# A change to a kernel

A Trainium2 kernel in Tile. Each change is traced through the code before it is run; then its result is given, and at the end why.

## The inputs

From the reference program:

~~~python
D_MODEL = 2048
BATCH = 1
SEQ = 256
DEPTH = 1
GRID_W = 64
EPS = 1e-6
ROPE_THETA = 10000.0
DA_HEADS = 4
DA_HEAD_DIM = 128
DA_WIDTH = DA_HEADS * 2 * DA_HEAD_DIM
Q_BLOCK = 128
NA_HEADS = 8
NA_HEAD_DIM = 128
NA_WIDTH = NA_HEADS * NA_HEAD_DIM
NA_KH_MAX = 8
NA_KW = 16
D_FF = 4 * D_MODEL
N_BRANCHES = 2
IN_SPLITS = [DA_WIDTH, DA_WIDTH, DA_WIDTH, NA_WIDTH, NA_WIDTH, NA_WIDTH, N_BRANCHES * D_MODEL]
IN_COLS = sum(IN_SPLITS)
PE_DIM = 256
MIX_WIDTH = D_MODEL
ML_WIDTH = MIX_WIDTH // 2
ML_HEADS = 4
ML_DV = ML_WIDTH // ML_HEADS
ML_DQK = ML_DV // 2
ML_QK = ML_HEADS * ML_DQK
ML_CONV = 4
ML_CHUNK = 64
HG_WIDTH = MIX_WIDTH - ML_WIDTH
HG_EXPAND = 128
HG_HEADS = HG_WIDTH // HG_EXPAND
HG_DV = HG_WIDTH // HG_HEADS
HG_FDIM = HG_HEADS * HG_EXPAND
HG_CHUNK = 64
SPLIT_SIZES = (ML_QK, ML_QK, ML_WIDTH, ML_WIDTH, ML_WIDTH, ML_HEADS, ML_HEADS,
               HG_FDIM, HG_FDIM, HG_WIDTH, HG_WIDTH)
IN_COLS_2 = sum(SPLIT_SIZES)
_drawn_inputs = setup_inputs
def setup_inputs(seed=0):
    out = dict(first_inputs(seed))
    for name, value in second_inputs(seed + 1).items():
        if name != "x":
            out[name + "_2"] = value
    return out
def setup_inputs(seed=0):
    import zlib
    import numpy as np
    out = dict(_drawn_inputs(seed))
    spreads = {}
    factors = {'na_rpb': 3.279,
     'conv_b_2': 8.0,
     'ml_b_i_2': 64.0,
     'ml_norm_w_2': 8.0,
     'hg_lb_2': 3.043,
     'hg_norm_w_2': 5.051,
     'pe_norm_w_2': 40.51}
    for name, (base, spread) in spreads.items():
        noise = np.random.default_rng([zlib.crc32(name.encode()), seed]).standard_normal(out[name].shape)
        drawn = base * np.exp(spread * noise) if base else spread * noise
        out[name] = __import__('jax').numpy.asarray(drawn.astype(out[name].dtype))
    for name, factor in factors.items():
        out[name] = (out[name] * factor).astype(out[name].dtype)
    return out
~~~

## The kernel

This version passes the check below.

~~~python
import math
from contextlib import ExitStack
import numpy as np
import concourse.bass as bass
import concourse.tile as tile
from concourse import mybir
F32 = mybir.dt.float32
F32R = mybir.dt.float32r
I8 = mybir.dt.int8
I32 = mybir.dt.int32
AF = mybir.ActivationFunctionType
ALU = mybir.AluOpType
AX = mybir.AxisListType
P = 128
T = 256
D = 2048
EPS = 1e-6
SCALE = 128.0 ** -0.5
LAMBDA_INIT = 0.8 - 0.6 * math.exp(0.0)
NEG = -1e30
C_MIX, C_MLP, C_N2, C_PE = 0, 16, 32, 48
C_SUB, C_LAM, C_CW, C_CB, C_LB, C_BIF = 64, 66, 70, 102, 110, 126
C_ML = 134
NCOL = 150
K_ID, K_ONE = 0, 128
NCONST = 256
K_WIN, K_ROPE = 0, 64
NCONST_A = 64 + 2 * T
K_U, K_TRI = 0, 128
NCONST_C = 384
class Acts:
    def __init__(self):
        self.tiles = []
    def both(self, kt):
        return self.tiles[kt // 2][:, kt % 2, :, :].rearrange("p s t -> p (s t)")
    def hi(self, kt, t=None):
        x = self.tiles[kt // 2][:, kt % 2, 0, :]
        return x if t is None else x[:, t * P : (t + 1) * P]
    def lo(self, kt, t=None):
        x = self.tiles[kt // 2][:, kt % 2, 1, :]
        return x if t is None else x[:, t * P : (t + 1) * P]
def body(nc, tc, a, tap=lambda n, x: None):
    with ExitStack() as ctx:
        _body(ctx, nc, tc, a, tap)
def _body(ctx, nc, tc, a, tap):
    V, S, G, TE = nc.vector, nc.scalar, nc.gpsimd, nc.tensor
    def pool(name, bufs=1, psum=False, stack=ctx):
        kw = {"space": bass.MemoryType.PSUM} if psum else {}
        return stack.enter_context(tc.tile_pool(name=name, bufs=bufs, **kw))
    cpool = pool("const")
    rawp = pool("raw", 3)
    wp = pool("wsplit", 4)
    actp = pool("act", 16)
    mmp = pool("mm", 4, True)
    tpp = pool("tp", 2, True)
    atp = pool("at", 2, True)
    uid = [0]
    def nm(s):
        uid[0] += 1
        return f"{s}_{uid[0]}"
    def ps_mm():
        return mmp.tile([P, 512], F32, tag="mm", name=nm("mm"))
    def ps_tp():
        return tpp.tile([P, 512], F32, tag="tp", name=nm("tp"))
    def ps_at():
        return atp.tile([P, 512], F32, tag="at", name=nm("at"))
    def act2():
        return actp.tile([P, 2, 2, T], F32R, tag="act", name=nm("act"))
    last_copy = [None]
    def split_w(r):
        wh = wp.tile([P, 1024], F32R, tag="wh", name=nm("wh"))
        wl = wp.tile([P, 1024], F32R, tag="wl", name=nm("wl"))
        last_copy[0] = S.activation(wh, r, AF.Copy)
        V.tensor_tensor(wl, r, wh.bitcast(F32), ALU.subtract)
        return wh, wl
    def load_unit(src):
        raw = rawp.tile([P, 2048], F32, tag="raw", name=nm("raw"))
        nc.sync.dma_start(raw, src)
        parts = []
        for h in range(2):
            parts.append(split_w(raw[:, h * 1024 : (h + 1) * 1024]))
        return parts
    pending = []
    behind_units = []
    def flush():
        while pending:
            pending.pop(0)()
    def panel(src, acts, nunits, lead=1, after=None):
        ps = [ps_mm(), ps_mm()]
        nk = nunits * 4
        def step(t, kt, parts):
            k = kt % 4
            wh, wl = (w[:, (k % 2) * 512 : (k % 2 + 1) * 512] for w in parts[k // 2])
            h, l = acts.hi(kt, t), acts.lo(kt, t)
            TE.matmul(ps[t], h, wh, start=(kt == 0), stop=False)
            TE.matmul(ps[t], h, wl, start=False, stop=False)
            TE.matmul(ps[t], l, wh, start=False, stop=(kt == nk - 1))
        last = []
        for u in range(nunits):
            with tc.issue_after(after.ins) if u == 0 and after is not None else ExitStack():
                parts = load_unit(src[u])
            if u >= nunits - lead:
                last.append((u, parts))
                continue
            for kt in range(4 * u, 4 * u + 4):
                for t in range(2):
                    step(t, kt, parts)
            if u == 1:
                flush()
            for _ in range(2):
                if behind_units:
                    behind_units.pop(0)()
        for t in range(2):
            for u, parts in last:
                for kt in range(4 * u, 4 * u + 4):
                    step(t, kt, parts)
        return ps
    def chunk_mm(ps, parts, acts, nk, w0=0):
        def wide(kt):
            i = w0 + kt
            w = parts[i // 8][0][:, (i % 8) * P : (i % 8 + 1) * P]
            TE.matmul(ps, w, acts.both(kt), start=(kt == 0), stop=(kt == nk - 1))
        def narrow(kt):
            i = w0 + kt
            w = parts[i // 8][1][:, (i % 8) * P : (i % 8 + 1) * P]
            TE.matmul(ps[:, 0:T], w, acts.hi(kt), start=False, stop=False)
        half = nk // 2
        for kt in range(half):
            wide(kt)
        for kt in range(nk):
            narrow(kt)
        for kt in range(half, nk):
            wide(kt)
    def chunk(src, acts):
        parts = load_unit(src)
        ps = ps_mm()
        chunk_mm(ps, parts, acts, 16)
        flush()
        return ps
    def chunk_pair(src_a, src_b, acts, after):
        with tc.issue_after(after.ins):
            parts = [load_unit(src_a), load_unit(src_b)]
        ps = [ps_mm(), ps_mm()]
        def both(kt, part):
            for i in range(2):
                w = parts[i][kt // 8][part][:, (kt % 8) * P : (kt % 8 + 1) * P]
                if part == 0:
                    TE.matmul(ps[i], w, acts.both(kt), start=(kt == 0), stop=(kt == 15))
                else:
                    TE.matmul(ps[i][:, 0:T], w, acts.hi(kt), start=False, stop=False)
        for kt in range(15):
            both(kt, 0)
            if kt >= 4:
                both(kt - 4, 1)
        for kt in range(11, 16):
            both(kt, 1)
        both(15, 0)
        return ps
    def halves(out, ps, lo):
        with tc.high_priority():
            S.activation(lo, ps[:, T : 2 * T], AF.Copy)
            V.tensor_tensor(out, ps[:, 0:T], lo, ALU.add)
    cst = cpool.tile([P, NCONST], F32, name="cst")
    cols = cpool.tile([P, NCOL], F32, name="cols")
    eps = cpool.tile([P, 1], F32, name="eps")
    one1 = cpool.tile([P, 1], F32, name="one1")
    V.memset(eps, EPS)
    V.memset(one1, 1.0)
    ident = cst[:, K_ID : K_ID + P]
    ones = cst[:, K_ONE : K_ONE + P]
    def col(i):
        return cols[:, i : i + 1]
    small_n = [0]
    def small(w):
        return cpool.tile([P, w], F32, name=nm("s"))
    def rstd(ss, n, dim):
        sd = small(n)
        S.activation(sd, ss, AF.Sqrt, bias=eps, scale=1.0 / dim)
        r = small(n)
        V.reciprocal(r, sd)
        return r
    def load_sqrt(after):
        S.activation(small(1), after, AF.Sqrt)
    def split(acts, kt, src, colscale=None):
        n = src.shape[1]
        if kt // 2 == len(acts.tiles):
            acts.tiles.append(act2())
        tl = acts.tiles[kt // 2]
        if colscale is None:
            h, l = (tl[:, kt % 2 : kt % 2 + n, s, :] for s in range(2))
            last = S.activation(h, src, AF.Copy)
            V.tensor_tensor(l, src, h.bitcast(F32), ALU.subtract)
        else:
            for i in range(n):
                h, l = acts.hi(kt + i), acts.lo(kt + i)
                last = S.activation(h, src[:, i, :], AF.Copy, scale=colscale(kt + i))
                V.scalar_tensor_tensor(l, src[:, i, :], colscale(kt + i), h.bitcast(F32), ALU.mult, ALU.subtract)
        return last
    def split_T(acts, kt0, n, src, colscale=None, wide=False):
        for k in range(0, n, 2):
            tp = (ps_at if wide and k % 4 else ps_tp)().rearrange("p (k t) -> p k t", t=T)
            for i in range(2):
                for t in range(2):
                    TE.transpose(tp[:, i, t * P : (t + 1) * P], src(t)[:, (k + i) * P : (k + i + 1) * P], ident)
            last = split(acts, kt0 + k, tp, colscale)
        return last
    def row_of(r, dst, dg):
        ps = ps_tp()
        for t in range(2):
            V.tensor_scalar(dg[:, t * P : (t + 1) * P], ident, r[:, t : t + 1], None, ALU.mult)
        for t in range(2):
            TE.matmul(ps[:, t * P : (t + 1) * P], ones, dg[:, t * P : (t + 1) * P], start=True, stop=True)
        S.activation(dst, ps[:, 0:T], AF.Copy)
    def sumsq(src, accum, junk, scale=1.0):
        S.activation(junk, src, AF.Square, scale=scale, accum_out=accum)
    xn = Acts()
    stackA = ExitStack()
    gA = pool("gA", 12, stack=stackA)
    tA = pool("tA", 1, stack=stackA)
    def g4A(shape, dt=F32):
        return gA.tile(shape, dt, tag="g4", name=nm("g4"))
    def z2(shape=(P, 512), tag="z", bufs=3, p=None):
        return (p or tA).tile(list(shape), F32, tag=tag, name=nm(tag), bufs=bufs)
    def later(tile_, src, after):
        G.tensor_copy(tile_[0:1, 0:1], after)
        nc.gpsimd.dma_start(tile_, src)
    cols0 = tA.tile([P, 16], F32, name="cols0")
    nc.gpsimd.dma_start(cols0, a["cols"][:, C_MIX : C_MIX + 16])
    S.activation(small(1), one1, AF.Copy)
    xts, raws = [], []
    for g in range(8):
        if g % 2 == 0:
            xts.append(g4A([P, 4, T]))
            raws.append(rawp.tile([P, 2048], F32, tag="raw", name=nm("raw")))
        n = 2 if g == 0 else 1
        for j in range(n):
            k0, k1 = 2 * g + 2 * j // n, 2 * g + 2 * (j + 1) // n
            nc.sync.dma_start(xts[-1][:, k0 % 4 : k0 % 4 + k1 - k0, :], a["xT"][:, k0:k1, :])
            sl = slice(j * 1024 // n, (j + 1) * 1024 // n)
            nc.sync.dma_start(raws[-1][:, g % 2 * 1024 : (g % 2 + 1) * 1024][:, sl], a["w_0"][g][:, sl])
    warm = ps_at()
    zero = tA.tile([P, 512], F32, name="zero", tag="junk", bufs=1)
    V.memset(zero, 0.0)
    for i in range(2):
        TE.matmul(warm, zero[:, 0:P], zero, start=True, stop=True)
    first = [ps_mm() for _ in range(3)] + [ps_at()]
    for g in range(8):
        xn.tiles.append(act2())
        raw = raws[g // 2][:, g % 2 * 1024 : (g % 2 + 1) * 1024]
        wh = wp.tile([P, 1024], F32R, tag="wh", name=nm("wh"))
        wl = wp.tile([P, 1024], F32R, tag="wl", name=nm("wl"))
        n = 2 if g == 0 else 1
        for j in range(2):
            kt = 2 * g + j
            c, h, x = cols0[:, kt : kt + 1], xn.hi(kt), xts[g // 2][:, kt % 4, :]
            S.activation(h, x, AF.Copy, scale=c)
            V.scalar_tensor_tensor(xn.lo(kt), x, c, h.bitcast(F32), ALU.mult, ALU.subtract)
            if j < n:
                sl = slice(j * 1024 // n, (j + 1) * 1024 // n)
                S.activation(wh[:, sl], raw[:, sl], AF.Copy)
                V.tensor_tensor(wl[:, sl], raw[:, sl], wh[:, sl].bitcast(F32), ALU.subtract)
        def mm(j, c, part):
            kt = 2 * g + j
            sl = slice((4 * j + c) * P, (4 * j + c + 1) * P)
            if part == 0:
                TE.matmul(first[c], wh[:, sl], xn.both(kt), start=(kt == 0), stop=(kt == 15))
            else:
                TE.matmul(first[c][:, 0:T], wl[:, sl], xn.hi(kt), start=False, stop=False)
        if g < 7:
            for j in range(2):
                for part in range(2):
                    for c in range(4):
                        mm(j, c, part)
        else:
            for c in range(4):
                for j, part in ((0, 0), (0, 1), (1, 1), (1, 0)):
                    mm(j, c, part)
        if g == 1:
            there = xn.hi(2 * g)[0:1, 0:1].bitcast(F32)
            cstA = tA.tile([P, NCONST_A], F32, name="cstA")
            later(cstA, a["constsA"], there)
    rope_q = cstA[:, K_ROPE : K_ROPE + 2 * T].rearrange("p (s t) -> p s t", t=T)
    def rope_chunk(ps, dst, tabs):
        z, sw, lo = (z2([P, T], "z") for _ in range(3))
        halves(z, ps, lo)
        for i in range(2):
            S.activation(sw[64 * i : 64 * i + 64], z[64 - 64 * i : 128 - 64 * i], AF.Copy)
        G.tensor_tensor(sw, sw, tabs[:, 1, :], ALU.mult)
        V.tensor_tensor(z, z, tabs[:, 0, :], ALU.mult)
        V.tensor_tensor(dst, z, sw, ALU.add)
    w_q = a["w_q"]
    qaT = [g4A([P, 4, T]) for _ in range(2)]
    ss1 = small(8)
    for c in range(8):
        rope_chunk(first[c] if c < 4 else chunk(w_q[c - 4], xn), qaT[c // 4][:, c % 4, :], rope_q)
        if c == 0:
            later(cols, a["cols"], qaT[0][0:1, 0, 0:1])
            later(cst, a["consts"], qaT[0][0:1, 0, 0:1])
        if c >= 4:
            i = c - 4
            xp = g4A([P, 2, 512])
            G.tensor_copy(xp[0:1, 0, 0:1], qaT[0][0:1, i, 0:1])
            nc.sync.dma_start(xp, a["x"][:, :, i * 512 : (i + 1) * 512])
            with tc.issue_after(last_copy[0].ins):
                for t in range(2):
                    sumsq(xp[:, t, :], ss1[:, t * 4 + i : t * 4 + i + 1], z2([P, 512], "junk", 1))
    ss1r = small(2)
    V.tensor_reduce(ss1r, ss1.rearrange("p (t i) -> p t i", i=4), AX.X, ALU.add)
    r1 = rstd(ss1r, 2, D)
    r1s = small(2)
    V.tensor_scalar(r1s, r1, SCALE, None, ALU.mult)
    w_k = [chunk(w_q[4 + c], xn) for c in range(3)]
    r1row = tA.tile([P, T], F32, name="r1row")
    row_of(r1, r1row, z2([P, 512], "junk", 1))
    rope_k = tA.tile([P, 2, T], F32, name="rope_k")
    G.tensor_tensor(rope_k, rope_q, r1row.unsqueeze(1).to_broadcast([P, 2, T]), ALU.mult)
    lam_pr = small(2)
    V.tensor_tensor(lam_pr, cols[:, C_LAM : C_LAM + 2], cols[:, C_LAM + 2 : C_LAM + 4], ALU.mult)
    lam_ps = ps_at()
    TE.matmul(lam_ps[:, 0:2], ones, lam_pr, start=True, stop=True)
    lam_e = small(2)
    S.activation(lam_e, lam_ps[:, 0:2], AF.Exp)
    neglam = small(1)
    V.tensor_scalar(neglam, lam_e[:, 1:2], lam_e[:, 0:1], LAMBDA_INIT, ALU.subtract, ALU.subtract)
    def v_panels(src, acts, r, alloc, after=None):
        vt = [alloc([P, 1024]) for _ in range(2)]
        for p in range(2):
            ps = panel(src[p], acts, 4, 1, after if p == 0 else None)
            for t in range(2):
                S.activation(vt[t][:, p * 512 : (p + 1) * 512], ps[t], AF.Copy, scale=r[:, t : t + 1])
        return vt
    kaT = [g4A([P, 4, T]) for _ in range(2)]
    for c in range(8):
        rope_chunk(w_k[c] if c < 3 else chunk(w_q[4 + c], xn), kaT[c // 4][:, c % 4, :], rope_k)
    w_v = a["w_v"]
    va = v_panels(w_v[0:2], xn, r1, g4A)
    oa = Acts()
    ss_a = small(8)
    o_raw = [g4A([P, 2, 2, T]) for _ in range(2)]
    for h in range(4):
        pT_ps = ps_tp().rearrange("p (k t) -> p k t", t=T)
        for q in range(2):
            sc = ps_at().rearrange("p (c k) -> p c k", k=T)
            for c in range(2):
                i = (2 * h + c) % 4
                TE.matmul(sc[:, c, :], qaT[h // 2][:, i, q * P : (q + 1) * P], kaT[h // 2][:, i, :], start=True, stop=True)
            nmx = small(2)
            V.tensor_reduce(nmx, sc, AX.X, ALU.max, negate=True)
            V.tensor_scalar(nmx, nmx, r1s[:, q : q + 1], None, ALU.mult)
            e = z2([P, 2, T], "e", 2)
            sm = small(2)
            for c in range(2):
                S.activation(e[:, c, :], sc[:, c, :], AF.Exp, bias=nmx[:, c : c + 1], scale=r1s[:, q : q + 1], accum_out=sm[:, c : c + 1])
            rs = small(2)
            V.reciprocal(rs, sm)
            c1 = small(1)
            V.tensor_tensor(c1, rs[:, 1:2], neglam, ALU.mult)
            V.tensor_scalar(e[:, 0, :], e[:, 0, :], rs[:, 0:1], None, ALU.mult)
            pr = z2([P, T], "p", 2)
            V.scalar_tensor_tensor(pr, e[:, 1, :], c1, e[:, 0, :], ALU.mult, ALU.add)
            for k in range(2):
                TE.transpose(pT_ps[:, k, q * P : (q + 1) * P], pr[:, k * P : (k + 1) * P], ident)
        pT = z2([P, 2, T], "pT", 2)
        S.activation(pT, pT_ps, AF.Copy)
        o_ps = ps_at().rearrange("p (q v) -> p q v", v=T)
        for q in range(2):
            for k in range(2):
                TE.matmul(o_ps[:, q, :], pT[:, k, q * P : (q + 1) * P], va[k][:, h * T : (h + 1) * T], start=(k == 0), stop=(k == 1))
        S.activation(o_raw[h // 2][:, h % 2, :, :], o_ps, AF.Copy)
        for q in range(2):
            sumsq(o_raw[h // 2][:, h % 2, q, :], ss_a[:, 2 * h + q : 2 * h + q + 1], z2([P, T], "p", 2))
    rs_a = rstd(ss_a, 8, T)
    for h in range(4):
        on_t = []
        for q in range(2):
            z = z2([P, T], "p", 2)
            V.tensor_scalar(z, o_raw[h // 2][:, h % 2, q, :], rs_a[:, 2 * h + q : 2 * h + q + 1], 1.0 - LAMBDA_INIT, ALU.mult, ALU.mult)
            on_t.append(z)
        split_T(oa, 2 * h, 2, lambda t: on_t[t], lambda kt: col(C_SUB + kt % 2))
    qnT = [g4A([P, 4, T]) for _ in range(2)]
    knT = [g4A([P, 4, T]) for _ in range(2)]
    for c in range(8):
        halves(qnT[c // 4][:, c % 4, :], chunk(w_q[12 + c], xn), z2([P, T], "z"))
    for c in range(8):
        d = knT[c // 4][:, c % 4, :]
        halves(d, chunk(w_q[20 + c], xn), z2([P, T], "z"))
        G.tensor_tensor(d, d, r1row, ALU.mult)
    vn = v_panels(w_v[2:4], xn, r1, g4A)
    on = Acts()
    win = cstA[:, K_WIN : K_WIN + 64]
    for h in range(8):
        bias = tA.tile([P, 6, 64], F32, tag="bias", name=nm("bias"), bufs=4)
        G.tensor_copy(bias[0:1, 0, 0:1], qaT[1][0:1, 3, 0:1])
        nc.gpsimd.dma_start(bias, a["rpb"][:, 6 * h : 6 * h + 6, :])
        G.tensor_tensor(bias, bias, win.unsqueeze(1).to_broadcast([P, 6, 64]), ALU.add)
        sc = ps_at().rearrange("p (q k) -> p q k", k=T)
        for q in range(2):
            TE.matmul(sc[:, q, :], qnT[h // 4][:, h % 4, q * P : (q + 1) * P], knT[h // 4][:, h % 4, :], start=True, stop=True)
        s2 = z2([P, 2, T], "e", 2)
        for q in range(2):
            u0 = 2 - 2 * q
            V.scalar_tensor_tensor(
                s2[:, q, :], sc[:, q, :], r1s[:, q : q + 1], bias[:, u0 : u0 + 4, :].rearrange("p u c -> p (u c)"),
                ALU.mult, ALU.add,
            )
        nmx = small(2)
        V.tensor_reduce(nmx, s2, AX.X, ALU.max, negate=True)
        sm = small(2)
        for q in range(2):
            S.activation(s2[:, q, :], s2[:, q, :], AF.Exp, bias=nmx[:, q : q + 1], accum_out=sm[:, q : q + 1])
        rs = small(2)
        V.reciprocal(rs, sm)
        pT_ps = ps_tp().rearrange("p (k t) -> p k t", t=T)
        for q in range(2):
            V.tensor_scalar(s2[:, q, :], s2[:, q, :], rs[:, q : q + 1], None, ALU.mult)
            for k in range(2):
                TE.transpose(pT_ps[:, k, q * P : (q + 1) * P], s2[:, q, k * P : (k + 1) * P], ident)
        pT = z2([P, 2, T], "pT", 2)
        S.activation(pT, pT_ps, AF.Copy)
        o_ps = ps_at()[:, 0:T]
        for k in range(2):
            TE.matmul(o_ps, vn[k][:, h * P : (h + 1) * P], pT[:, k, :], start=(k == 0), stop=(k == 1))
        split(on, h, o_ps.unsqueeze(1))
    gates = [g4A([P, 4, T]) for _ in range(8)]
    for c in range(32):
        g = gates[c // 4][:, c % 4, :]
        halves(g, chunk(w_q[28 + c], xn), z2([P, T], "z"))
        G.tensor_tensor(g, g, r1row, ALU.mult)
        if c % 4 == 3:
            S.activation(gates[c // 4], gates[c // 4], AF.Sigmoid)
    mixed = Acts()
    for c in range(16):
        parts = load_unit(a["w_br"][c])
        ps = [ps_mm(), ps_mm()]
        for b, acts in enumerate((oa, on)):
            g = gates[4 * b + c // 4][:, c % 4, :]
            z, lo = z2([P, T], "zm", 4), z2([P, T], "z")
            chunk_mm(ps[b], parts, acts, 8, 8 * b)
            halves(z, ps[b], lo)
            G.tensor_tensor(g, g, z, ALU.mult)
        ga, gb = gates[c // 4][:, c % 4, :], gates[4 + c // 4][:, c % 4, :]
        V.tensor_tensor(ga, ga, gb, ALU.add)
        split(mixed, c, ga.unsqueeze(1))
    stackA.close()
    resp = pool("res")
    ee = [resp.tile([P, D], F32, name=f"ee{t}") for t in range(2)]
    res = [resp.tile([P, D], F32, name=f"res{t}") for t in range(2)]
    stackB = ExitStack()
    accp = pool("acc", 1, stack=stackB)
    tB = pool("tB", 1, stack=stackB)
    wrow = accp.tile([P, D], F32, name="wrow")
    yw = [accp.tile([P, D], F32, name=f"yw{t}") for t in range(2)]
    for t in range(2):
        nc.gpsimd.dma_start(res[t], a["x"][:, t, :])
    nc.gpsimd.dma_start(wrow, a["rows"][0:1, 0:D].to_broadcast([P, D]))
    pT = accp.tile([P, 2, T], F32, name="pT")
    nc.gpsimd.dma_start(pT, a["pT"])
    pa = Acts()
    pa.tiles.append(accp.tile([P, 2, 2, T], F32R, name="pa"))
    split(pa, 0, pT)
    def embed(u, parts):
        for c in range(2):
            ps = [ps_mm(), ps_mm()]
            for k in range(2):
                wh, wl = (w[:, c * 512 : (c + 1) * 512] for w in parts[k])
                for t in range(2):
                    h, l = pa.hi(k, t), pa.lo(k, t)
                    TE.matmul(ps[t], h, wh, start=(k == 0), stop=False)
                    TE.matmul(ps[t], h, wl, start=False, stop=False)
                    TE.matmul(ps[t], l, wh, start=False, stop=(k == 1))
            for t in range(2):
                o = (2 * u + c) * 512
                S.activation(ee[t][:, o : o + 512], ps[t], AF.Copy)
    def sum_rstd(ss, t, more=None):
        s2 = small(1)
        V.tensor_reduce(s2, ss[:, 4 * t : 4 * t + 4], AX.X, ALU.add)
        r = rstd(s2, 1, D)
        if more is not None:
            V.tensor_tensor(r, r, more[:, t : t + 1], ALU.mult)
        return r
    def post_norm(acts, cbase, r):
        first = None
        with tc.high_priority():
            for p in range(4):
                sl = slice(p * 512, (p + 1) * 512)
                for t in range(2):
                    update = V.scalar_tensor_tensor(res[t][:, sl], yw[t][:, sl], r[t], res[t][:, sl], ALU.mult, ALU.add)
                first = update if p == 0 else first
        last = None
        with tc.high_priority():
            for p in range(4):
                sl = slice(p * 512, (p + 1) * 512)
                last = split_T(acts, 4 * p, 4, lambda t: res[t][:, sl], lambda kt: col(cbase + kt), True)
        return first, last
    def next_rstd(out, junk):
        ssn = small(8)
        for p in range(4):
            sl = slice(p * 512, (p + 1) * 512)
            with tc.issue_after(last_copy[0].ins):
                for t in range(2):
                    sumsq(res[t][:, sl], ssn[:, t * 4 + p : t * 4 + p + 1], junk())
            yield
        s2n, sd = small(2), small(2)
        V.tensor_reduce(s2n, ssn.rearrange("p (t i) -> p t i", i=4), AX.X, ALU.add)
        S.activation(sd, s2n, AF.Sqrt, bias=eps, scale=1.0 / D)
        V.reciprocal(out, sd)
        yield
    ss_y = small(8)
    ry = []
    for p in range(4):
        sl = slice(p * 512, (p + 1) * 512)
        ps = panel(a["w_out"][p], mixed, 4, 2 if p == 3 else 1)
        for t in range(2):
            if p == 3:
                load_sqrt(ss_y[:, t * 4 + 2 : t * 4 + 3])
            with tc.high_priority() if p == 3 else ExitStack():
                sumsq(ps[t], ss_y[:, t * 4 + p : t * 4 + p + 1], z2([P, 512], "junk", 1, tB))
                V.tensor_tensor(yw[t][:, sl], ps[t], wrow[:, sl], ALU.mult)
                if p == 3:
                    ry.append(sum_rstd(ss_y, t))
    parts = load_unit(a["w_pe"][0])
    h2 = Acts()
    first, last = post_norm(h2, C_MLP, ry)
    embed(0, parts)
    up_first = chunk_pair(a["w_up"][0], a["w_up"][1], h2, first)
    r2 = small(2)
    r2_steps = next_rstd(r2, lambda: z2([P, 512], "junk", 1, tB))
    nc.gpsimd.dma_start(wrow, a["rows"][0:1, D : 2 * D].to_broadcast([P, D]))
    r2q = small(2)
    ss_d = small(8)
    rd = []
    for qt in range(4):
        u = Acts()
        for c in range(16):
            ps = up_first[c] if qt == 0 and c < 2 else chunk(a["w_up"][16 * qt + c], h2)
            if qt == 0 and 4 <= c < 9:
                next(r2_steps)
                if c == 8:
                    V.tensor_tensor(r2q, r2, r2, ALU.mult)
            z, lo = z2([P, T], "zu", 4, tB), z2([P, T], "z", 3, tB)
            halves(z, ps, lo)
            V.scalar_tensor_tensor(z, z, 0.0, z, ALU.max, ALU.mult)
            split(u, c, z.unsqueeze(1))
        for p in range(4):
            sl = slice(p * 512, (p + 1) * 512)
            ps = panel(a["w_down"][qt * 4 + p], u, 4, 2 if qt == 3 and p == 3 else 1)
            for t in range(2):
                end = qt == 3 and p == 3
                if end:
                    load_sqrt(ss_d[:, t * 4 + 2 : t * 4 + 3])
                with tc.high_priority() if end else ExitStack():
                    if qt == 0:
                        S.activation(yw[t][:, sl], ps[t], AF.Copy)
                    else:
                        V.tensor_tensor(yw[t][:, sl], yw[t][:, sl], ps[t], ALU.add)
                    if qt == 3:
                        sumsq(yw[t][:, sl], ss_d[:, t * 4 + p : t * 4 + p + 1], z2([P, 512], "junk", 1, tB), r2q[:, t : t + 1])
                    if end:
                        rd.append(sum_rstd(ss_d, t, r2q))
                    if qt == 3:
                        (V if end else G).tensor_tensor(yw[t][:, sl], yw[t][:, sl], wrow[:, sl], ALU.mult)
    parts = load_unit(a["w_pe"][1])
    u2 = Acts()
    first, last = post_norm(u2, C_N2, rd)
    embed(1, parts)
    stackB.close()
    stackC = ExitStack()
    gC = pool("gC", 7, stack=stackC)
    tC = pool("tC", 1, stack=stackC)
    def g4C(shape, dt=F32):
        return gC.tile(shape, dt, tag="g4", name=nm("g4"))
    def zC(shape=(P, 512), tag="z", bufs=2):
        return tC.tile(list(shape), F32, tag=tag, name=nm(tag), bufs=bufs)
    w_in2 = a["w_in2"]
    cstC = tC.tile([P, NCONST_C], F32, name="cstC")
    nc.gpsimd.dma_start(cstC, a["constsC"])
    lmask = tC.tile([P, 8, P], I8, name="lmask")
    lmask4 = g4C([P, 8, P], I32)
    gw = small(128)
    later(gw, a["w_if"], res[0][0:1, 0:1])
    nc.gpsimd.dma_start(lmask4, a["lmask"])
    G.tensor_copy(lmask, lmask4)
    lmax = small(8)
    V.tensor_tensor(lmax, cols[:, C_LB : C_LB + 8], cols[:, C_LB + 8 : C_LB + 16], ALU.max)
    le = small(16)
    for i in range(2):
        V.tensor_tensor(le[:, 8 * i : 8 * i + 8], cols[:, C_LB + 8 * i : C_LB + 8 * i + 8], lmax, ALU.subtract)
    S.activation(le, le, AF.Exp)
    lb, omlb = small(8), small(8)
    lsum = small(8)
    V.tensor_tensor(lsum, le[:, 0:8], le[:, 8:16], ALU.add)
    V.reciprocal(lsum, lsum)
    V.tensor_tensor(lb, le[:, 0:8], lsum, ALU.mult)
    V.tensor_scalar(omlb, lb, -1.0, 1.0, ALU.mult, ALU.add)
    gwp = tC.tile([P, 256], F32R, name="gwp")
    w_q2 = a["w_q2"]
    r3 = small(2)
    r3_steps = next_rstd(r3, zC)
    for i in range(5):
        behind_units.append(lambda: next(r3_steps))
    hi_v = v_panels(w_in2[0:2], u2, r3, lambda s: actp.tile(s, F32, tag="act", name=nm("hi")), first)
    r3row = tC.tile([P, T], F32, name="r3row")
    row_of(r3, r3row, zC())
    o_hg = []
    ss_h = small(16)
    def hgrn_group(g):
        f, kk, q = g4C([P, 4, T]), g4C([P, 4, T]), g4C([P, 4, T])
        for i in range(4):
            h = 4 * g + i
            z = zC([P, T], "zf", 2)
            halves(z, chunk(w_q2[8 * g + i], u2), zC([P, T], "zl", 1))
            G.tensor_tensor(z, z, r3row, ALU.mult)
            S.activation(f[:, i, :], z, AF.Sigmoid)
            S.activation(kk[:, i, :], z, AF.Sigmoid, scale=-1.0)
            V.tensor_scalar(f[:, i, :], f[:, i, :], omlb[:, h : h + 1], lb[:, h : h + 1], ALU.mult, ALU.add)
            V.tensor_scalar(kk[:, i, :], kk[:, i, :], omlb[:, h : h + 1], None, ALU.mult)
        for i in range(4):
            halves(q[:, i, :], chunk(w_q2[8 * g + 4 + i], u2), zC([P, T], "zl", 1))
        A = tC.tile([P, 3, 4, P], F32, tag="A", name=nm("A"), bufs=1)
        G.memset(A[:, 0:2], 0.0)
        def level(l):
            for blk in range(2):
                b0 = blk * P
                ps = ps_at().rearrange("p (h t) -> p h t", t=P)
                if l == 6:
                    for h in range(4):
                        TE.matmul(ps[0:64, h, 64:P], kk[:, h, b0 : b0 + 64], q[:, h, b0 + 64 : b0 + P], start=True, stop=True)
                    V.tensor_copy(A[0:64, blk, :, 64:P], ps[0:64, :, 64:P])
                    continue
                if l == 7:
                    for h in range(4):
                        TE.matmul(ps[:, h, :], kk[:, h, b0 : b0 + P], q[:, h, b0 : b0 + P], start=True, stop=True)
                    V.copy_predicated(A[:, blk], lmask[:, l, :].unsqueeze(1).to_broadcast([P, 4, P]), ps)
                    continue
                b = 1 << l
                n = 64 // b
                def later_half(x):
                    return x.rearrange("p (n two b) -> p n two b", two=2, b=b)[:, :, 1, :]
                ps = ps.rearrange("p h t -> p (h t)")[:, 0:T].rearrange("p (h n b) -> p h n b", h=4, b=b)
                for h in range(4):
                    TE.matmul(ps[:, h], kk[:, h, b0 : b0 + P], later_half(q[:, h, b0 : b0 + P]), start=True, stop=True)
                V.copy_predicated(
                    A[:, blk].rearrange("p h (n two b) -> p h n two b", two=2, b=b)[:, :, :, 1, :],
                    later_half(lmask[:, l, :]).unsqueeze(1).to_broadcast([P, 4, n, b]),
                    ps,
                )
        level(7)
        V.tensor_tensor(q, q, f, ALU.mult)
        tot = f.rearrange("p h t -> p (h t)")
        for l in range(7):
            b = 1 << l
            n = 1024 // (2 * b)
            level(l)
            qv = q.rearrange("p h t -> p (h t)").rearrange("p (n two b) -> p n two b", two=2, b=b)
            kv = kk.rearrange("p h t -> p (h t)").rearrange("p (n two b) -> p n two b", two=2, b=b)
            tv = tot.rearrange("p (n two) -> p n two", two=2)
            tl = tv[:, :, 0:1].to_broadcast([P, n, b])
            tr = tv[:, :, 1:2].to_broadcast([P, n, b])
            V.tensor_tensor(qv[:, :, 1, :], qv[:, :, 1, :], tl, ALU.mult)
            V.tensor_tensor(kv[:, :, 0, :], kv[:, :, 0, :], tr, ALU.mult)
            if l < 6:
                nt = zC([P, 512 >> (l % 2)], f"tot{l % 2}", 1)[:, 0:n]
                V.tensor_tensor(nt, tv[:, :, 0], tv[:, :, 1], ALU.mult)
                tot = nt
        ps = ps_at().rearrange("p (h t) -> p h t", t=P)
        for h in range(4):
            TE.matmul(ps[:, h, :], kk[:, h, 0:P], q[:, h, P:T], start=True, stop=True)
        S.activation(A[:, 2], ps, AF.Copy)
        o = g4C([P, 2, 512])
        for t in range(2):
            ps = ps_at()
            for h in range(4):
                hs = slice((4 * g + h) * P, (4 * g + h + 1) * P)
                po = ps[:, h * P : (h + 1) * P]
                if t == 0:
                    TE.matmul(po, A[:, 0, h, :], hi_v[0][:, hs], start=True, stop=True)
                else:
                    TE.matmul(po, A[:, 2, h, :], hi_v[0][:, hs], start=True, stop=False)
                    TE.matmul(po, A[:, 1, h, :], hi_v[1][:, hs], start=False, stop=True)
            S.activation(o[:, t, :], ps, AF.Copy, scale=r3[:, t : t + 1])
            sq = zC()
            G.tensor_tensor(sq, o[:, t, :], o[:, t, :], ALU.mult)
            V.tensor_reduce(
                ss_h[:, t * 8 + 4 * g : t * 8 + 4 * g + 4], sq.rearrange("p (h v) -> p h v", v=P), AX.X, ALU.add
            )
        o_hg.append(o)
    hgrn_group(0)
    hgrn_group(1)
    cq = [g4C([P, 4, T]) for _ in range(2)]
    for p in range(2):
        cin = g4C([P, 4, T + 3])
        G.memset(cin[:, :, 0:3], 0.0)
        for i in range(4):
            c = 4 * p + i
            z = zC([P, T], "zf", 2)
            halves(z, chunk(w_q2[16 + c], u2), zC([P, T], "zl", 1))
            V.tensor_tensor(cin[:, i, 3 : 3 + T], z, r3row, ALU.mult)
            d = cq[p][:, i, :]
            S.activation(d, cin[:, i, 0:T], AF.Identity, bias=col(C_CB + c), scale=col(C_CW + c * 4))
            for k in range(1, 4):
                V.scalar_tensor_tensor(d, cin[:, i, k : k + T], col(C_CW + c * 4 + k), d, ALU.mult, ALU.add)
        for i in range(2):
            sg = zC()
            dv = cq[p][:, 2 * i : 2 * i + 2, :].rearrange("p h t -> p (h t)")
            S.activation(sg, dv, AF.Sigmoid)
            G.tensor_tensor(dv, dv, sg, ALU.mult)
    qT, kT = cq
    gw4 = gw.rearrange("p (b c) -> p b c", c=32)
    gh, gl = (gwp.rearrange("p (b s c) -> p b s c", s=2, c=32)[:, :, i, :] for i in range(2))
    S.activation(gh, gw4, AF.Copy)
    V.tensor_tensor(gl, gw4, gh.bitcast(F32), ALU.subtract)
    fold = small(8)[0:40]
    V.tensor_tensor(fold, ident[0:40, 0:8], ident[0:40, 32:40], ALU.add)
    gps = ps_at()
    gate = tC.tile([P, 2, 8], F32, name="gate")
    for kt in range(16):
        c0 = kt // 4 * 64 + kt % 4 * 8
        TE.matmul(gps[0:40, :], gwp[:, c0 : c0 + 40], u2.both(kt), start=(kt == 0), stop=(kt == 15))
    grow = actp.tile([P, 1024], F32, tag="act", name=nm("grow"))[0:40, 0:512]
    with tc.high_priority():
        S.activation(grow, gps[0:40, :], AF.Copy)
    def s8():
        return small(8).rearrange("p (t h) -> p t h", h=4)
    fpre = gate[:, :, 4:8]
    ipre = gate[:, :, 0:4]
    ab, lf, mn, Bc, aj, fl = (s8() for _ in range(6))
    mrows_all = g4C([P, 2 * (P + T) + T])
    mrows = mrows_all[0:4]
    mrow_all = mrows_all[:, 2 * (P + T) :]
    G.memset(mrow_all, 0.0)
    rows = [mrows[:, i * (P + T) : (i + 1) * (P + T)] for i in range(2)]
    mrow = mrows[:, 2 * (P + T) :]
    for i in range(2):
        G.memset(rows[i][:, 0:P], -3.0e38)
    def log_f():
        gtp = ps_tp()
        for t in range(2):
            o = gtp[:, t * 8 : t * 8 + 8]
            for i in range(2):
                TE.matmul(o, grow[:, i * T + t * P : i * T + (t + 1) * P], fold, start=(i == 0), stop=(i == 1))
        for t in range(2):
            o = gtp[:, t * 8 : t * 8 + 8]
            V.scalar_tensor_tensor(gate[:, t, :], o, r3[:, t : t + 1], cols[:, C_BIF : C_BIF + 8], ALU.mult, ALU.add)
        S.activation(ab, fpre, AF.Abs)
        S.activation(ab, ab, AF.Exp, scale=-1.0)
        S.activation(ab, ab, AF.Ln, bias=one1)
        V.tensor_scalar(mn, fpre, 0.0, None, ALU.min)
        V.tensor_tensor(lf, mn, ab, ALU.subtract)
    def sums_f():
        Bp = ps_at()
        U = cstC[:, K_U : K_U + P]
        TE.matmul(Bp[:, 0:4], U, lf[:, 0, :], start=True, stop=True)
        TE.matmul(Bp[:, 4:8], ones, lf[:, 0, :], start=True, stop=False)
        TE.matmul(Bp[:, 4:8], U, lf[:, 1, :], start=False, stop=True)
        V.tensor_copy(Bc, Bp[:, 0:8].rearrange("p (t h) -> p t h", h=4))
        V.tensor_tensor(aj, ipre, Bc, ALU.subtract)
        rp = ps_at()
        for t in range(2):
            TE.transpose(rp[0:4, t * P : (t + 1) * P], aj[:, t, :], ident)
        V.tensor_copy(rows[0][:, P:], rp[0:4, 0:T])
        for i in range(8):
            s = 1 << i
            src, dst = rows[i % 2], rows[(i + 1) % 2]
            V.tensor_tensor(dst[:, P:], src[:, P:], src[:, P - s : P + T - s], ALU.max)
        V.tensor_scalar(mrow, rows[0][:, P:], 0.0, None, ALU.max)
    vx = [g4C([P, 4, 257]) for _ in range(2)]
    for t in range(2):
        G.memset(vx[t][:, :, 256:257], 1.0)
    for p in range(2):
        pending.append((log_f, sums_f)[p])
        ps = panel(w_in2[2 + p], u2, 4)
        for t in range(2):
            S.activation(
                vx[t][:, 2 * p : 2 * p + 2, 0:256], ps[t].rearrange("p (h v) -> p h v", v=256), AF.Copy,
                scale=r3[:, t : t + 1],
            )
    num = [actp.tile([P, 1024], F32, tag="act", name=nm("num")) for _ in range(2)]
    dm, ss_m = s8(), s8()
    tri2 = cstC[:, K_TRI : K_TRI + T]
    for h in range(4):
        mb = ps_tp()[:, 0:T]
        TE.matmul(mb, ident[:, h : h + 1].to_broadcast([P, P]), mrow_all, start=True, stop=True)
        sp = ps_at()
        TE.matmul(sp[:, 0:T], kT[:, h, 0:P], qT[:, h, :], start=True, stop=True)
        TE.matmul(sp[:, T : T + P], kT[:, h, P:T], qT[:, h, P:T], start=True, stop=True)
        e = zC()
        V.tensor_tensor(e[:, 0:T], tri2, mb, ALU.subtract)
        V.tensor_tensor(e[:, T : T + P], tri2[:, 0:P], mb[:, P:T], ALU.subtract)
        S.activation(e[:, 0:T], e[:, 0:T], AF.Exp, bias=aj[:, 0, h : h + 1])
        S.activation(e[:, T : T + P], e[:, T : T + P], AF.Exp, bias=aj[:, 1, h : h + 1])
        V.scalar_tensor_tensor(e[:, 0 : T + P], sp[:, 0 : T + P], SCALE, e[:, 0 : T + P], ALU.mult, ALU.mult)
        for t in range(2):
            np_ = ps_at()[:, 0:257]
            if t == 0:
                TE.matmul(np_, e[:, 0:P], vx[0][:, h, :], start=True, stop=True)
            else:
                TE.matmul(np_, e[:, P:T], vx[0][:, h, :], start=True, stop=False)
                TE.matmul(np_, e[:, T : T + P], vx[1][:, h, :], start=False, stop=True)
            S.activation(num[t][:, h * 256 : (h + 1) * 256], np_[:, 0:256], AF.Copy)
            S.activation(dm[:, t, h : h + 1], np_[:, 256:257], AF.Abs)
            sumsq(num[t][:, h * 256 : (h + 1) * 256], ss_m[:, t, h : h + 1], zC([P, 256], "zl", 1))
    mp = ps_at()
    for t in range(2):
        TE.transpose(mp[:, t * 4 : t * 4 + 4], mrow[:, t * P : (t + 1) * P], ident[0:4, 0:4])
    V.tensor_tensor(fl, mp[:, 0:8].rearrange("p (t h) -> p t h", h=4), Bc, ALU.add)
    S.activation(fl, fl, AF.Exp, scale=-1.0)
    V.tensor_tensor(dm, dm, fl, ALU.max)
    V.tensor_tensor(dm, dm, dm, ALU.mult)
    V.tensor_scalar(dm, dm, EPS * 256.0, None, ALU.mult)
    V.tensor_tensor(ss_m, ss_m, dm, ALU.add)
    sd = s8()
    S.activation(sd, ss_m, AF.Sqrt, scale=1.0 / 256.0)
    rm = s8()
    V.reciprocal(rm, sd)
    rh = rstd(ss_h, 16, P)
    y = Acts()
    so = [actp.tile([P, 1024], F32, tag="act", name=nm("so")) for _ in range(2)]
    for p in range(2):
        ps = panel(w_in2[4 + p], u2, 4)
        sl = slice(p * 512, (p + 1) * 512)
        for t in range(2):
            S.activation(so[t][:, sl], ps[t], AF.Sigmoid, scale=r3[:, t : t + 1])
    for p in range(2):
        ps = panel(w_in2[6 + p], u2, 4)
        sl = slice(p * 512, (p + 1) * 512)
        for t in range(2):
            sz = zC()
            S.activation(sz, ps[t], AF.Sigmoid, scale=r3[:, t : t + 1])
            V.scalar_tensor_tensor(sz, ps[t], r3[:, t : t + 1], sz, ALU.mult, ALU.mult)
            G.tensor_tensor(so[t][:, sl], so[t][:, sl], sz, ALU.mult)
            for h in (2 * p, 2 * p + 1):
                hs = slice(h * 256, (h + 1) * 256)
                V.scalar_tensor_tensor(so[t][:, hs], num[t][:, hs], rm[:, t, h : h + 1], so[t][:, hs], ALU.mult, ALU.mult)
        pending.append(lambda p=p, sl=sl: split_T(y, 4 * p, 4, lambda t: so[t][:, sl], lambda kt: col(C_ML + kt)))
    for g in range(2):
        o = o_hg[g]
        for t in range(2):
            ov = o[:, t, :].rearrange("p (h v) -> p h v", v=P)
            rb = rh[:, t * 8 + 4 * g : t * 8 + 4 * g + 4].unsqueeze(2).to_broadcast([P, 4, P])
            G.tensor_tensor(ov, ov, rb, ALU.mult)
    for p in range(2):
        ps = panel(w_in2[8 + p], u2, 4)
        o = o_hg[p]
        for t in range(2):
            sg = zC()
            S.activation(sg, ps[t], AF.Sigmoid, scale=r3[:, t : t + 1])
            V.scalar_tensor_tensor(sg, ps[t], r3[:, t : t + 1], sg, ALU.mult, ALU.mult)
            V.tensor_tensor(o[:, t, :], o[:, t, :], sg, ALU.mult)
        pending.append(lambda p=p, o=o: split_T(y, 8 + 4 * p, 4, lambda t: o[:, t, :], lambda kt: col(C_ML + kt)))
    flush()
    stackC.close()
    stackD = ExitStack()
    eD = pool("eD", 1, stack=stackD)
    tD = pool("tD", 1, stack=stackD)
    wfin = eD.tile([P, D], F32, name="wfin")
    nc.gpsimd.dma_start(wfin, a["rows"][0:1, 2 * D : 3 * D].to_broadcast([P, D]))
    h3 = Acts()
    ss4 = small(8)
    for p in range(4):
        sl = slice(p * 512, (p + 1) * 512)
        ps = panel(a["w_out2"][p], y, 4)
        for t in range(2):
            V.tensor_tensor(res[t][:, sl], res[t][:, sl], ps[t], ALU.add)
        pending.append(lambda p=p, sl=sl: split_T(h3, 4 * p, 4, lambda t: res[t][:, sl], lambda kt: col(C_PE + kt)))
        for t in range(2):
            sumsq(res[t][:, sl], ss4[:, t * 4 + p : t * 4 + p + 1], z2([P, 512], "junk", 1, tD))
    s24 = small(2)
    V.tensor_reduce(s24, ss4.rearrange("p (t i) -> p t i", i=4), AX.X, ALU.add)
    r4 = rstd(s24, 2, D)
    flush()
    ss5 = small(16)
    def gate_in(p, t, i, ps):
        sl = slice(p * 512 + i * T, p * 512 + (i + 1) * T)
        g = z2([P, T], p=tD, tag="g", bufs=6)
        S.activation(g, ps[:, i * T : (i + 1) * T], AF.Sigmoid, scale=r4[:, t : t + 1])
        if p == 3 and i == 1:
            load_sqrt(g[:, 0:1])
        gated = z2([P, T], p=tD, tag="g", bufs=6)
        V.tensor_tensor(gated, g, ee[t][:, sl], ALU.mult)
        V.tensor_tensor(res[t][:, sl], res[t][:, sl], gated, ALU.add)
        sumsq(res[t][:, sl], ss5[:, t * 8 + 2 * p + i : t * 8 + 2 * p + i + 1], z2([P, T], "junk", 1, tD))
        if not (p == 3 and t == 1):
            G.tensor_tensor(res[t][:, sl], res[t][:, sl], wfin[:, sl], ALU.mult)
    def finish(t):
        s25 = small(1)
        V.tensor_reduce(s25, ss5[:, t * 8 : t * 8 + 8], AX.X, ALU.add)
        r5 = rstd(s25, 1, D)
        if t == 0:
            S.activation(small(1), r5, AF.Sigmoid)
        sl = [slice(p * 512, (p + 1) * 512) for p in range(4)]
        out = a["out"][:, t, :]
        if t == 0:
            for p in range(4):
                V.tensor_scalar(res[t][:, sl[p]], res[t][:, sl[p]], r5, None, ALU.mult)
            nc.sync.dma_start(out, res[t])
        else:
            for p in range(2):
                S.activation(res[t][:, sl[p]], res[t][:, sl[p]], AF.Copy, scale=r5)
                nc.scalar.dma_start(out[:, sl[p]], res[t][:, sl[p]])
            V.tensor_scalar(res[t][:, sl[2]], res[t][:, sl[2]], r5, None, ALU.mult)
            nc.sync.dma_start(out[:, sl[2]], res[t][:, sl[2]])
            V.scalar_tensor_tensor(res[t][:, sl[3]], res[t][:, sl[3]], r5, wfin[:, sl[3]], ALU.mult, ALU.mult)
            nc.sync.dma_start(out[:, sl[3]], res[t][:, sl[3]])
    for p in range(4):
        ps = panel(a["w_pg"][p], h3, 4, 2 if p == 3 else 1)
        for t in range(2):
            for i in range(2):
                gate_in(p, t, i, ps[t])
            if p == 3:
                finish(t)
    stackD.close()
def _pack(w, kper=4, cols=512):
    k, c = w.shape
    w = w.reshape(k // (P * kper), kper, P, c // cols, cols).transpose(3, 0, 2, 1, 4)
    return np.ascontiguousarray(w).reshape(c // cols, k // (P * kper), P, kper * cols)
def _packc(w):
    k, c = w.shape
    w = w.reshape(k // P, P, c // P, P).transpose(2, 1, 0, 3)
    return np.ascontiguousarray(w).reshape(c // P, P, k)
def _consts():
    f = np.float32
    j = np.arange(P)[:, None]
    t = np.arange(P)[None, :]
    c = np.zeros((P, NCONST), f)
    c[:, K_ID : K_ID + P] = np.eye(P)
    c[:, K_ONE : K_ONE + P] = 1.0
    ca = np.zeros((P, NCONST_A), f)
    q = np.arange(P)[:, None] % 64
    k = np.arange(64)[None, :]
    start = np.clip(q - 8, 0, 48)
    ca[:, K_WIN : K_WIN + 64] = np.where((k >= start) & (k < start + 16), 0.0, NEG)
    inv = f(1.0) / (f(10000.0) ** (np.arange(0, 128, 2, dtype=f) / f(128)))
    ang = np.arange(T, dtype=f)[:, None] * inv[None, :].astype(f)
    ca[:, K_ROPE : K_ROPE + T] = np.tile(np.cos(ang).T, (2, 1))
    ca[:, K_ROPE + T : K_ROPE + 2 * T] = np.concatenate([-np.sin(ang).T, np.sin(ang).T])
    cc = np.zeros((P, NCONST_C), f)
    cc[:, K_U : K_U + P] = j <= t
    cc[:, K_TRI : K_TRI + P] = np.where(j > t, NEG, 0.0)
    m = np.zeros((P, 8, P), np.int32)
    for l in range(7):
        m[:, l] = ((t >> l) & 1 == 1) & ((t >> l) == (j >> l) + 1)
    m[:, 7] = j == t
    return c, ca, cc, m
def prep(i):
    f = lambda n: np.asarray(i[n])
    d = {}
    x = f("x")[0]
    d["x"] = np.ascontiguousarray(x.reshape(2, P, D).transpose(1, 0, 2))
    d["xT"] = np.ascontiguousarray(x.reshape(T, 16, P).transpose(2, 1, 0))
    w1 = f("w_in")[0]
    d["w_0"] = np.ascontiguousarray(w1[:, 0:512].reshape(8, 2, P, 512).transpose(0, 2, 1, 3)).reshape(8, P, 1024)
    d["w_q"] = np.concatenate([_packc(w1[:, s:e]) for s, e in ((512, 2048), (3072, 5120), (6144, 10240))])
    d["w_v"] = np.concatenate([_pack(w1[:, s:e]) for s, e in ((2048, 3072), (5120, 6144))])
    d["w_br"] = np.concatenate([_packc(f("w_branch_a")[0]), _packc(f("w_branch_b")[0])], axis=2)
    d["w_out"] = _pack(f("w_out")[0])
    d["w_up"] = _packc(f("w_up")[0])
    wd = f("w_down")[0]
    d["w_down"] = np.concatenate([_pack(wd[q * 2048 : (q + 1) * 2048]) for q in range(4)])
    w2 = f("w_in_2")[0]
    o = np.cumsum([0, 512, 512, 1024, 1024, 1024, 4, 4, 1024, 1024, 1024, 1024])
    mq, mv, mo, mz = o[0], o[2], o[3], o[4]
    hq, hf, hi, hg = o[7], o[8], o[9], o[10]
    sec = [(hf, 512), (hq, 512), (hf + 512, 512), (hq + 512, 512), (mq, 1024)]
    d["w_q2"] = np.concatenate([_packc(w2[:, s : s + n]) for s, n in sec])
    d["w_in2"] = np.concatenate([_pack(w2[:, s : s + 1024]) for s in (hi, mv, mo, mz, hg)])
    d["w_if"] = np.ascontiguousarray(w2[:, o[5] : o[7]].reshape(16, P, 8).transpose(1, 0, 2)).reshape(P, 128)
    d["w_out2"] = _pack(f("w_out_2")[0])
    d["w_pg"] = _pack(f("w_pg_2")[0])
    d["w_pe"] = _pack(f("w_pe_2")[0], 2, 1024)[:, 0]
    d["pT"] = np.ascontiguousarray(f("p_2")[0, 0].reshape(T, 2, P).transpose(2, 1, 0))
    cc = lambda v: v.reshape(-1, P).T
    cw = f("conv_w_2")[0].reshape(4, 8, P).transpose(2, 1, 0).reshape(P, 32)
    d["cols"] = np.ascontiguousarray(np.concatenate([
        cc(f("norm_mix_pre")[0]), cc(f("norm_mlp_pre")[0]), cc(f("norm_w_2")[0]), cc(f("pe_norm_w_2")[0]),
        cc(f("subln_w")[0]), cc(f("lam_q1")[0]), cc(f("lam_q2")[0]), cc(f("lam_k1")[0]), cc(f("lam_k2")[0]),
        cw, cc(f("conv_b_2")[0]), cc(f("hg_lb_2")[0]), cc(f("hg_lb_2")[1]),
        np.tile(f("ml_b_i_2"), (P, 1)), np.tile(f("ml_b_f_2"), (P, 1)),
        cc(f("ml_norm_w_2")[0]), cc(f("hg_norm_w_2")[0]),
    ], axis=1))
    d["rows"] = np.concatenate([
        f("norm_mix_post")[0], f("norm_mlp_post")[0], f("final_norm_w_2"),
    ])[None, :]
    rp = f("na_rpb")[0]
    s = (np.arange(P) // 64)[:, None, None]
    c = (np.arange(P) % 64)[:, None, None]
    u = np.arange(6)[None, :, None]
    k = np.arange(64)[None, None, :]
    dr = u - 2 - s + 7
    dc = np.clip(k - c + 15, 0, 30)
    b = rp[:, dr, dc]
    d["rpb"] = np.ascontiguousarray(b.transpose(1, 0, 2, 3)).reshape(P, 48, 64)
    d["consts"], d["constsA"], d["constsC"], d["lmask"] = _consts()
    return d
def kernel(**inputs):
    import concourse.bacc as bacc
    from concourse.bass_utils import run_bass_kernel_spmd
    arrays = prep(inputs)
    nc = bacc.Bacc("TRN2", target_bir_lowering=False, num_devices=1)
    aps = {n: nc.dram_tensor(f"in_{n}", v.shape, mybir.dt.from_np(v.dtype), kind="ExternalInput").ap() for n, v in arrays.items()}
    aps["out"] = nc.dram_tensor("out_0", (P, 2, D), F32, kind="ExternalOutput").ap()
    with tile.TileContext(nc) as tc:
        body(nc, tc, aps)
    r = run_bass_kernel_spmd(nc, [{f"in_{n}": v for n, v in arrays.items()}], core_ids=[0])
    out = np.asarray(r.results[0]["out_0"])
    return np.ascontiguousarray(out.transpose(1, 0, 2)).reshape(1, T, D)
~~~

## The check

Each version is built for the chip and then run in the instruction-level simulator with its race detector on. The run must end, and the outputs must be finite and agree with the reference within bounds. A version can fail by a data race, a semaphore race, a deadlock, NaN or inf, wrong values, a read of memory that it has not written, or a refusal by the build. The simulator fills memory that was never written with NaN and refuses most reads of bytes that still belong to an earlier tile. Tile gives a tile its slot at its first write; tiles of one tag take their slots in the order in which the code first writes them, while other ready work may be reordered; a deadlock over slots is found when the kernel is built.

## Change 1, to the kernel above

~~~diff
--- before.py
+++ after.py
@@ -107,8 +107,8 @@
                     step(t, kt, parts)
             if u == 1:
                 flush()
-            for _ in range(2):
-                if behind_units:
+            for _ in range(3):
+                if behind_units and u >= 1:
                     behind_units.pop(0)()
         for t in range(2):
             for u, parts in last:
@@ -225,7 +225,7 @@
         G.tensor_copy(tile_[0:1, 0:1], after)
         nc.gpsimd.dma_start(tile_, src)
     cols0 = tA.tile([P, 16], F32, name="cols0")
-    nc.gpsimd.dma_start(cols0, a["cols"][:, C_MIX : C_MIX + 16])
+    nc.scalar.dma_start(cols0, a["cols"][:, C_MIX : C_MIX + 16])
     S.activation(small(1), one1, AF.Copy)
     xts, raws = [], []
     for g in range(8):
@@ -300,7 +300,7 @@
             i = c - 4
             xp = g4A([P, 2, 512])
             G.tensor_copy(xp[0:1, 0, 0:1], qaT[0][0:1, i, 0:1])
-            nc.sync.dma_start(xp, a["x"][:, :, i * 512 : (i + 1) * 512])
+            nc.gpsimd.dma_start(xp, a["x"][:, :, i * 512 : (i + 1) * 512])
             with tc.issue_after(last_copy[0].ins):
                 for t in range(2):
                     sumsq(xp[:, t, :], ss1[:, t * 4 + i : t * 4 + i + 1], z2([P, 512], "junk", 1))
~~~

### Trace

**Step 1. Hunks in order.**
- Hunk 1, `panel`: pops per unit go from two to three and only when `u >= 1`. It touches the times at which the `next(r3_steps)` closures are traced, and so `r3`, its `ssn` columns, tag "z" of `tC`, and the `last_copy[0]` that each `issue_after` sees.
- Hunk 2: the `cols0` load ([P,16] float32 in `tA`) is issued from ScalarE instead of GpSimd.
- Hunk 3: the four `xp` loads ([P,2,512], tag "g4") are issued from GpSimd instead of sync.

**Step 2. Hunk 1: does the count of pops still reach five before `r3` is read?** `next_rstd` yields once in each of four loop trips and once after `V.reciprocal(out, sd)`, so five `next` calls write `r3`. Five closures are appended by `for i in range(5)`. The following call is `v_panels(w_in2[0:2], u2, r3, ...)`, whose panels have nunits = 4, lead = 1.
- u = 0: steps are traced, no pop.
- u = 1: `flush()`, then three pops: columns p = 0, 1, 2 of `ssn`.
- u = 2: two pops: p = 3, then the reduce, Sqrt and reciprocal.
- u = 3: `u >= nunits - lead` holds, so `continue` skips the pops.

The total is 3 + 2 = 5, with the reciprocal traced inside panel p = 0. The first reader, `S.activation(vt[t]..., scale=r[:, t : t + 1])`, follows the return of that panel. The earlier form gave 2 + 2 + 1, also five. The margin is now zero, since there are just six pop chances, but five are needed. Correction: six chances against five needed leaves one spare. `r3` is written before its first read.

**Step 3. Could a popped step run too often or in another panel?** `behind_units` is filled only after the MLP and is empty when panel p = 1 starts. A sixth `next` would raise StopIteration, and `if behind_units` is tested before each pop, so it never happens.

**Step 4. Does the later tracing make a wait cycle on ScalarE or on slots?** The sums of p = 0..2 now get an edge to the last copy of unit 1, and p = 3 to the last copy of unit 2. Unit 0 takes two "wh" slots, unit 1 the other two. Unit 2 needs the slots that unit 0's matmuls free; those matmuls need `u2`, written by `split_T` in `post_norm`, traced earlier and independent of `ssn`. `zC` tag "z" has two buffers; each junk tile is written by one Square and read by nothing, so the slots free one after another. Only the evacuation of panel 0 waits on `r3`, and no earlier matmul waits on that evacuation: panels 0 and 1 hold two "mm" tiles each out of four, and unit 3 of panel 0 needs "wh" slots from unit 1, not `r3`. No edge points back.

**Step 5. Are the values the same?** `res` was last changed by `post_norm(u2, ...)` and is next written after `stackC`. The Square sums therefore read the same data at any of these points.

**Step 6. Hunk 2: may ScalarE issue this load, and who orders the readers?** The Trainium skill, in its DMA page, lists plain copies from ACT as HWDGE; there is no cast, since both sides are float32. `cols0` has no earlier writer and is the first tile of `tA`. The readers are `S.activation(h, x, AF.Copy, scale=c)` and the VectorE subtract. Issue on ScalarE's own queue does not order completion, so the reader needs the completion semaphore, which Tile creates from the tile's write. The instruction waits on nothing, so the queue is not held.

**Step 7. Hunk 3: is the new write ordered behind the one-element write?** `G.tensor_copy(xp[0:1, 0, 0:1], ...)` then `nc.gpsimd.dma_start(xp, ...)` overlap in bytes. The same queue alone would not promise completion, yet the overlap is a tracked write-after-write on one tile, so a semaphore stands between them. Shapes are [P,2,512] on both sides, float32: 256 runs of 2 KiB, no cast.

**Step 8. Can GpSimd's order block it?** Ahead of the load stand `G.tensor_tensor(sw, ...)` of the chunks traced so far, which need ScalarE's `sw` copies. The Square of `xp` sits on ScalarE and waits for the load. A cycle would need that Square ahead of those copies in an order where the load is behind them; one dependency-respecting schedule fixes all queues, so that cannot arise. Slots: four `xts`, two `qaT`, four `xp` make ten of 12 "g4", none of which is recycled there.

**Step 9. Weighing.** No fault was found. The riskiest access is the `r3` scale read in `v_panels`, closed by the pops at u = 1 and u = 2 totalling five. A small doubt stays over mixing ScalarE and sync loads at the start, where Tile assigns the semaphores. The forecast is that the version passes.

Verdict before the run: it passes the check (chance of passing: 94 in 100).

### Result

The version passed the check.

## Why change 1 passed

A near version read memory that it had not written, or went out of bounds:

~~~text
RuntimeError: Attempt to read data for sbuf tensor s_2071_11793 (id: 1818) accessed memory that's uninitialized
~~~

From that version to this one:

~~~diff
--- before.py
+++ after.py
@@ -108,5 +108,5 @@
             if u == 1:
                 flush()
-            for _ in range(2):
+            for _ in range(3):
                 if behind_units and u >= 1:
                     behind_units.pop(0)()
~~~

The easiest place to break is the first read of `r3`. `next_rstd` yields five times, and only the fifth `next` reaches `V.reciprocal(out, sd)`. `v_panels` reads the result straight after its first panel, in `scale=r[:, t : t + 1]`. With `nunits` 4 and `lead` 1, unit 3 leaves through `continue`, and `u >= 1` shuts out unit 0, so only units 1 and 2 can pop.

`for _ in range(3)` gives six chances for five closures: three at unit 1, two at unit 2. The reciprocal is therefore traced before panel 0 is evacuated, and Tile orders the read behind it.

The near version has `range(2)`: two pops at unit 1 and two at unit 2 make four. The fifth would come at unit 1 of the second panel, after the first evacuation had already been traced reading `r3`. Its message names an uninitialized `s_2071_11793`; the prefix "s" is the name `small` gives, so the tile is likely `r3`. The rule that decides is from the code's tracing order: a read written ahead of its only write has no write to wait for; the check then refuses the unwritten bytes.

On a chip. No chip run of this version is shown, and a pass in the simulator leaves that open.

The trace in hindsight. The forecast was right. Step 2 decided it: three pops at unit 1 and two at unit 2 make five before the first read. Its "margin is now zero" is wrong, and the step itself corrects it to one spare chance. Step 4 is false in "Only the evacuation of panel 0 waits on `r3`": the second panel's evacuation, `row_of(r3, r3row, zC())` and later `scale=r3[:, t : t + 1]` reads do too, though its conclusion stands. Step 8's "one dependency-respecting schedule fixes all queues" rests on a guess about the builder. The pass settles, for the simulator, step 9's doubt over mixing ScalarE and sync loads.

To carry over. When deferred steps are popped inside a loop, count the pops that really occur before the first reader, leaving out the trips that `continue` or a guard skips, and compare the count with the step that writes the value.
